# A change to a kernel

A Trainium2 kernel in raw Bass. Each change is traced through the code before it is run; then its result is given, and at the end why.

## The inputs

From the reference program:

~~~python
D_MODEL = 1024
BATCH = 1
SEQ = 512
DEPTH = 2
GRID_W = 64
CTX_LEN = 256
N_MIXERS = 2
N_A_LAYERS = (DEPTH + 1) // 2
N_B_LAYERS = DEPTH // 2
CHUNK = 64
EPS = 1e-6
N_MOD = 6
A_HEADS = 8
A_DK = D_MODEL // 16
A_DV = D_MODEL // 8
A_PROJ = 2 * A_HEADS * A_DK + 2 * A_HEADS * A_DV + 4 * A_HEADS
CONV_W = 5
B_HEADS = 8
B_DK = D_MODEL // B_HEADS
B_DV = D_MODEL // B_HEADS
B_PROJ = 2 * B_HEADS * B_DK + 2 * B_HEADS * B_DV
ROPE_BASE = 10000.0
N_EXPERTS = 16
EXPERT_FF = D_MODEL
CAPACITY_FACTOR = 2
DEPTH_2 = 1
MIX_WIDTH = D_MODEL
DA_HEADS = 4
DA_QK_DIM = 64
DA_V_DIM = 2 * DA_QK_DIM
DA_WIDTH = DA_HEADS * DA_V_DIM
GLA_HEADS = 4
GLA_V_DIM = 64
GLA_K_DIM = GLA_V_DIM // 2
GLA_WIDTH = GLA_HEADS * GLA_V_DIM
GLA_GATE_RANK = 16
GLA_GATE_NORM = 16.0
GLA_CHUNK = 64
POOL_WINDOWS = (2, 4, 8, 16)
POOL_GROUPS = 4
POOL_WIDTH = MIX_WIDTH - DA_WIDTH - GLA_WIDTH
POOL_GROUP_DIM = POOL_WIDTH // POOL_GROUPS
DA_Q_COLS = DA_HEADS * 2 * DA_QK_DIM
DA_V_COLS = DA_WIDTH
def setup_inputs(seed=0):
    out = dict(first_inputs(seed))
    for name, value in second_inputs(seed + 1).items():
        if name != "x":
            out[name + "_2"] = value
    return out
def setup_inputs(seed=0):
    import zlib
    import numpy as np
    out = dict(_drawn_inputs(seed))
    spreads = {}
    factors = {'norm_mix_g': 4.553,
     'norm_ffn_g': 4.888,
     'mlstm_conv_b': 8.0,
     'mlstm_igate_b': 8.0,
     'mlstm_head_norm_g': 5.833,
     'ret_group_norm_g': 8.0,
     'lambda_vecs_2': 5.166,
     'gla_gate_b_2': 5.596}
    for name, (base, spread) in spreads.items():
        noise = np.random.default_rng([zlib.crc32(name.encode()), seed]).standard_normal(out[name].shape)
        drawn = base * np.exp(spread * noise) if base else spread * noise
        out[name] = jnp.asarray(drawn.astype(out[name].dtype))
    for name, factor in factors.items():
        out[name] = (out[name] * factor).astype(out[name].dtype)
    return out
~~~

## The kernel

This version passes the check below. Parts that the changes do not touch are left out, as marked.

~~~python
from contextlib import ExitStack
import numpy as np
import concourse.bass as bass
from concourse import mybir
F32 = mybir.dt.float32
U32 = mybir.dt.uint32
ACT = mybir.ActivationFunctionType
ALU = mybir.AluOpType
AX_X = mybir.AxisListType.X
P = 128
D = 1024
KT = D // P
# ... lines 13 to 28 left out
GLA_HEADS, GLA_DK, GLA_DV, GLA_RANK, GLA_CHUNK = 4, 32, 64, 16, 64
# ... lines 30 to 44 left out
BOTH = ((0, LAT), (LAT, TOK))
LATENT = ((0, LAT),)
# ... lines 47 to 92 left out
    def squares(act, sig, c=None):
# ... lines 94 to 112 left out
class Feed:
    SLOTS = 4
    def __init__(self, nc, ctx, name, layers, slots=None):
        self.layers = layers
        self.first = [0]
        for w, _, _ in layers:
            self.first.append(self.first[-1] + w.shape[0])
# ... lines 120 to 123 left out
        self.sig = Signals(nc, name)
# ... lines 125 to 127 left out
    def place(self, g):
        layer = max(n for n in range(len(self.layers)) if self.first[n] <= g)
        return layer, g - self.first[layer]
    def chunks(self):
        return self.layers[self.at][0].shape[0]
    def slot(self, c):
        _, kt, cols = self.layers[self.at]
        return self.slots[:, (self.first[self.at] + c) % self.SLOTS, 0:kt * cols].rearrange("p (k n) -> p k n", k=kt)
    def fill(self, sp, free, limit=None):
        end = min(self.first[-1], self.first[self.at] + free + self.SLOTS, limit or self.first[-1])
# ... lines 138 to 143 left out
    def wait(self, eng, c):
        g = self.first[self.at] + c
# ... lines 146 to 154 left out
        self.K, self.dram, self.sig, self.parts = K, dram, sig, parts
        self.w = sb("ada_w", [P, KT, D])
        self.row = sb("ada_row", [P, D // 4])
        self.ps, self.ps_t = pb("ada_ps", [P, 512]), pb("ada_pst", [P, 512])
    def products(self, pe, n, landed):
        sig = self.sig
# ... lines 161 to 175 left out
        sig, K = self.sig, self.K
# ... lines 177 to 193 left out
class SideModulations(Modulations):
    PIECES = 4
    def __init__(self, nc, ctx, K, dram, sig, name, parts, room=None, blocks=None):
        sb = lambda n, s: ctx.enter_context(nc.sbuf_tensor(f"{name}_{n}", s, F32))
        self.K, self.dram, self.sig, self.parts = K, dram, sig, parts
# ... lines 199 to 201 left out
        self.bank = bank = ctx.enter_context(nc.psum_tensor(f"{name}_ada_ps", [P, 512], F32))
        self.ps, self.ps_t = bank[:, 0:256], bank[:, 256:512]
# ... lines 204 to 210 left out
        sig = self.sig
# ... lines 212 to 229 left out
class LateShift:
    CUTS = ((0, 4), (4, 6), (6, 8))
    def __init__(self, nc, K, dram, sixth, last):
        self.K, self.dram, self.sig, self.rooms = K, dram, Signals(nc, "late"), (sixth, last)
# ... lines 234 to 239 left out
    def borrow(self, row, bank):
        self.row, self.ps, self.ps_t = row, bank[:, 0:256], bank[:, 256:512]
    def tensor(self, pe):
        sig = self.sig
# ... lines 244 to 265 left out
def first_stage(nc, K, dram, prefetch):
    sig = Signals(nc, "first")
# ... lines 268 to 277 left out
                for n, (a, b) in enumerate(halves):
                    sp.dma_start(K.x[:, a:b], dram["x"][:, a:b]).then_inc(sig[f"x_{n}"], 16)
                sp.dma_start(K.ident[:], dram["ident"]).then_inc(sig["ident"], 16)
                for n, (a, b) in enumerate(halves):
                    sp.dma_start(mods.w[:, a:b], dram["ada_w"][0, 1][:, a:b]).then_inc(sig[f"w_{n}"], 16)
                prefetch(sp)
            @block.scalar
            def _(act):
                act.wait_ge(sig["vec"], 16)
                act.wait_ge(sig["cleared"], 1)
                for r, who in enumerate(("c", "c_ctx")):
                    ins = act.activation(K.cond[:, :, r], K.cols(who, KT), ACT.Silu)
                ins.then_inc(sig["cond"], 1)
                for k in range(KT):
                    if k % 4 == 0:
                        act.wait_ge(sig[f"x_{k // 4}"], 16)
                    act.activation(K.h[:, k], K.x[:, k], ACT.Square).then_inc(sig["squared"], 1)
                act.wait_ge(sig["summed"], 1)
                act.activation(K.sumsq[:], ps_q[:, 0:TOK], ACT.Copy).then_inc(sig["kept"], 1)
                act.wait_ge(sig["columns"], 1)
                act.activation(root, ps_c[:, 0:TT], ACT.Sqrt, bias=K.col("eps"), scale=1.0 / (32 * D)).then_inc(sig["root"], 1)
            @block.gpsimd
            def _(pool):
                pool.memset(K.ones[:], 1.0).then_inc(sig["ones"], 1)
            @block.tensor
            def _(pe):
                pe.wait_ge(sig["ones"], 1)
                for k in range(KT):
                    pe.wait_ge(sig["squared"], k + 1)
                    rows = slice(32 * (k % 4), 32 * (k % 4) + 32)
                    for a, b in BOTH:
                        mm = pe.matmul(ps_q[rows, a:b], K.ones[:, 0:32], K.h[:, k, a:b], start=(k < 4), stop=(k >= 4),
                                       skip_group_check=True)
                mm.then_inc(sig["summed"], 1)
                pe.wait_ge(sig["kept"], 1)
                for t in range(TT):
                    mm = pe.matmul(ps_c[:, t:t + 1], K.sumsq[:, t * P:(t + 1) * P], K.ones[:, 0:1], start=True, stop=True)
                mm.then_inc(sig["columns"], 1)
                pe.wait_ge(sig["cond"], 1)
                pe.wait_ge(sig["ident"], 16)
                mods.products(pe, 0, lambda k: pe.wait_ge(sig[f"w_{k // 4}"], 16) if k % 4 == 0 else None)
            @block.vector
            def _(dve):
                dve.memset(K.cond[:], 0.0).then_inc(sig["cleared"], 1)
                dve.wait_ge(sig["vec"], 16)
                dve.wait_ge(sig["root"], 1)
                dve.reciprocal(root, root)
                mods.evacuate(dve, 0)
    sig.release()
def seven(nc, K, dram, name, feed, rhs, sums, evacuate, make=True, by_token=False, mods=(), room=None, on_scalar=None,
          after=None, beside=None, limit=None, norm=None):
    _, kt, cols = feed.layers[feed.at]
    pair = by_token or cols == P
    half, hk = rhs.shape[2] // 2, kt // 2
    width = cols if pair else cols // 2
    groups = feed.chunks() // (2 if pair else 1)
    per = half // P if by_token else 1
    items = [(g, t) for g in range(groups) for t in range(per)]
    N = width if by_token else half
    sig = Signals(nc, name)
    beside = beside or {}
    T1, T2, T3, T4 = sums
    B = lambda j, i: rhs[:, j * hk:(j + 1) * hk, i * half:(i + 1) * half]
    def A(g, i, j):
        if pair:
            return feed.slot(2 * g + i)[:, j * hk:(j + 1) * hk, 0:width]
        return feed.slot(g)[:, j * hk:(j + 1) * hk, i * width:(i + 1) * width]
    def arrived(eng, g):
        for c in ((2 * g, 2 * g + 1) if pair else (g,)):
            feed.wait(eng, c)
    FIRST, LATER = (1, 2, 5, 6, 7, 3, 4), (1, 6, 5, 7, 2, 3, 4)
    order = lambda c: FIRST if c == 0 else LATER
    made = lambda c, p: 7 * c + order(c).index(p) + 1
    piece_at = ((1, 5, 9, 13), (21, 25, 29, 33)) if by_token else ((1, 3, 5, 8), (15, 17, 19, 22))
    piece_after = {divmod(at, 7): 4 * n + p for n in range(len(mods)) for p, at in enumerate(piece_at[n])}
    turned_in = {(3 * n + 2 if by_token else 2 * n + 1): n for n in range(len(mods))}
    with ExitStack() as ctx:
        S = ctx.enter_context(nc.sbuf_tensor(f"{name}_s", [P, 2, 3, hk, width], F32))
        keep = ctx.enter_context(nc.sbuf_tensor(f"{name}_keep", [P, 4, N], F32))
        first, fifth, U, V = (keep[:, n] for n in range(4))
# ... lines 358 to 363 stand in the diff
                norm.late.borrow(side.row, side.bank)
        with nc.Block() as block:
            @block.sync
            def _(sp):
                if "sync" in beside:
                    beside["sync"](sp, sig)
                feed.fill(sp, 0, limit)
                if side:
                    side.load(sp, 0)
                for c, (g, t) in enumerate(items):
                    if "sync_with" in beside:
                        beside["sync_with"](sp, c, lambda: sp.wait_ge(sig["product"], 7 * c))
                    for at in range(7):
                        m = piece_after.get((c, at))
                        if m is not None and m + 1 < 4 * len(mods):
                            side.load(sp, m + 1)
                    if t == per - 1 and feed.asked < (limit or feed.first[-1]):
                        sp.wait_ge(sig["product"], 7 * (c + 1))
                        feed.fill(sp, (g + 1) * (2 if pair else 1), limit)
            @block.gpsimd
            def _(pool):
                if "gpsimd" in beside:
                    beside["gpsimd"](pool, sig)
            @block.tensor
            def _(pe):
                if "tensor" in beside:
                    beside["tensor"](pe, sig)
                if norm:
                    norm.tensor(pe)
                for c, (g, t) in enumerate(items):
                    s1, s2, s4 = (S[:, g % 2, n] for n in range(3))
                    plan = {1: (0, A(g, 0, 0), B(0, 0), True), 6: (3, s2, T2, True), 5: (1, s1, T1, True),
                            7: (2, A(g, 1, 0), T3, True), 2: (0, A(g, 0, 1), B(1, 0), False),
                            3: (1, s4, B(1, 1), False), 4: (2, A(g, 1, 1), T4, False)}
                    for at, p in enumerate(order(c)):
                        b, w, x, begin = plan[p]
                        if p == 1:
                            arrived(pe, g)
                            if c >= 2:
                                pe.wait_ge(sig["c11"], c - 1)
                        elif p == 6:
                            pe.wait_ge(sig["s"], 4 * g + 3)
                            if make:
                                pe.wait_ge(sig["t"], 2)
                            if c >= 1:
                                pe.wait_ge(sig["u"], 2 * c - 1)
                        elif p == 5:
                            pe.wait_ge(sig["s"], 4 * g + 1)
                            if make:
                                pe.wait_ge(sig["t"], 1)
                            if c >= 2:
                                pe.wait_ge(sig["c12"], c - 1)
                        elif p == 7:
                            pe.wait_ge(sig["s"], 4 * g + 2)
                            if make:
# ... lines 419 to 425 stand in the diff
                            pe.wait_ge(sig["kept"], 2 * c + 2)
                        elif p == 4:
                            if make:
                                pe.wait_ge(sig["t"], 4)
                            pe.wait_ge(sig["c22"], c + 1)
                        for k in range(hk):
# ... lines 432 to 438 stand in the diff
                            side.piece(pe, piece_after[c, at])
                        if at == 5 and c in turned_in:
                            side.turn(pe, turned_in[c])
            @block.scalar
            def _(act):
                if norm:
                    norm.scalar(act)
                for c, (g, t) in enumerate(items):
# ... lines 447 to 452 stand in the diff
                        act.wait_ge(sig["u"], 2 * c)
                    act.activation(fifth, bank(c, 1), ACT.Copy).then_inc(sig["kept"], 1)
                    if on_scalar:
                        act.wait_ge(sig["product"], made(c, 2))
                        on_scalar(act, 2 * c, 0, half, bank(c, 0)).then_inc(sig["c11"], 1)
                    if "scalar" in beside:
                        beside["scalar"](act, sig, c)
            @block.vector
            def _(dve):
                step = Steps(dve, sig["dve"])
                def weight_sums(g):
                    arrived(dve, g)
                    if g >= 2:
                        dve.wait_ge(sig["product"], 7 * per * (g - 1))
                    s1, s2, s4 = (S[:, g % 2, n] for n in range(3))
                    dve.tensor_tensor(s1, A(g, 1, 0), A(g, 1, 1), ALU.add).then_inc(sig["s"], 1)
                    dve.tensor_tensor(A(g, 1, 0), A(g, 0, 0), A(g, 1, 0), ALU.subtract).then_inc(sig["s"], 1)
                    dve.wait_ge(sig["s"], 4 * g + 1)
                    dve.tensor_tensor(s2, s1, A(g, 0, 0), ALU.subtract).then_inc(sig["s"], 1)
                    dve.wait_ge(sig["s"], 4 * g + 3)
                    dve.tensor_tensor(s4, A(g, 0, 1), s2, ALU.subtract).then_inc(sig["s"], 1)
                if norm:
                    norm.vector(dve)
                    weight_sums(0)
                    norm.wait(dve, KT - 1)
                if make:
                    dve.tensor_tensor(T1, B(0, 1), B(0, 0), ALU.subtract).then_inc(sig["t"], 1)
                if not norm:
                    weight_sums(0)
                if make:
                    dve.wait_ge(sig["t"], 1)
                    dve.tensor_tensor(T2, B(1, 1), T1, ALU.subtract).then_inc(sig["t"], 1)
                    dve.tensor_tensor(T3, B(1, 1), B(0, 1), ALU.subtract).then_inc(sig["t"], 1)
                    dve.wait_ge(sig["t"], 2)
                    dve.tensor_tensor(T4, B(1, 0), T2, ALU.subtract).then_inc(sig["t"], 1)
                if "vector" in beside:
                    beside["vector"](dve, sig)
                for c, (g, t) in enumerate(items):
                    m = 2 * c
                    if by_token:
                        quads = {(0, 0): (t, 2 * g), (0, 1): (t + per, 2 * g), (1, 0): (t, 2 * g + 1), (1, 1): (t + per, 2 * g + 1)}
                    put = lambda i, k, psum, extra: (
                        evacuate(dve, step, *quads[i, k], psum, extra) if by_token else
                        evacuate(dve, step, m + i, k * half, (k + 1) * half, psum, extra))
                    dve.wait_ge(sig["product"], made(c, 6))
                    dve.wait_ge(sig["kept"], 2 * c + 1)
                    if c >= 1:
                        dve.wait_ge(sig["c21"], c)
                    dve.tensor_tensor(U, bank(c, 3), first, ALU.add).then_inc(sig["u"], 1)
                    dve.wait_ge(sig["kept"], 2 * c + 2)
                    dve.wait_ge(sig["u"], 2 * c + 1)
                    if c >= 1:
                        dve.wait_ge(sig["c22"], c)
                    dve.tensor_tensor(V, U, fifth, ALU.add).then_inc(sig["u"], 1)
                    dve.wait_ge(sig["u"], 2 * c + 2)
                    dve.wait_ge(sig["product"], made(c, 7))
                    put(1, 1, bank(c, 2), V).then_inc(sig["c22"], 1)
                    if c in turned_in:
                        side.keep_row(dve, turned_in[c])
                    if t == 0 and g + 1 < groups:
# ... lines 513 to 519 stand in the diff
                        side.finish(dve, turned_in[c])
                    dve.wait_ge(sig["product"], made(c, 4))
                    put(1, 0, bank(c, 2), U).then_inc(sig["c21"], 1)
                    if after:
                        after(dve, sig, c)
    feed.done()
    sig.release()
def four_sums(*rooms):
    out = []
    for room, n, half in rooms:
        for i in range(n):
            out.append(room[:, i * 4 * half:(i + 1) * 4 * half].rearrange("p (k t) -> p k t", k=4))
    return out
def tails(K):
    return [t[:, k:k + 4, LAT:TOK] for t in (K.x, K.h) for k in (0, 4)]
def silu_behind(out, width):
    def first(act, n, a, b, psum):
        return act.activation(out[:, n, a:b], psum, ACT.Silu)
    def others(act, sig, c):
        act.wait_ge(sig["c12"], c + 1)
        act.activation(out[:, 2 * c, width // 2:width], out[:, 2 * c, width // 2:width], ACT.Silu)
        act.wait_ge(sig["c21"], c + 1)
        act.activation(out[:, 2 * c + 1, 0:width], out[:, 2 * c + 1, 0:width], ACT.Silu)
    return first, others
def add_into(out):
    return lambda dve, step, n, a, b, psum, extra: plus(dve, out[:, n, a:b], psum, extra)
def plus(dve, out, psum, extra):
    if extra is None:
        return dve.tensor_copy(out, psum)
    return dve.tensor_tensor(out, psum, extra, ALU.add)
class Norm:
    def __init__(self, K, segments, gain, shift, given=False, late=None):
        self.K, self.segments, self.gain, self.shift, self.given, self.late = K, segments, gain, shift, given, late
        self.tiles = segments[-1][1] // P
    def begin(self, nc, ctx, sig, name, ps, columns):
        self.sig, self.ps, self.columns = sig, ps, columns
        sb = lambda n, s: ctx.enter_context(nc.sbuf_tensor(f"{name}_{n}", s, F32))
        self.root = sb("norm_root", [P, TT])
        self.diag = self.K.sumsq[:].rearrange("p (t i) -> p t i", i=P)
    def wait(self, eng, k):
        eng.wait_ge(self.sig["normed"], k + 1)
    def tensor(self, pe):
        K, sig = self.K, self.sig
        if not self.given:
            for t in range(self.tiles):
                mm = pe.matmul(self.columns[:, t:t + 1], K.sumsq[:, t * P:(t + 1) * P], K.ones[:, 0:1], start=True, stop=True)
            mm.then_inc(sig["norm_summed"], 1)
        pe.wait_ge(sig["norm_diag"], 1)
        for a, b in self.segments:
            mm = pe.matmul(self.ps[:, a:b], K.ones[:], self.K.sumsq[:, a:b], start=True, stop=True)
        mm.then_inc(sig["norm_spread"], 1)
        if self.late:
            self.late.tensor(pe)
    def scalar(self, act, meanwhile=None):
        K, sig = self.K, self.sig
        if not self.given:
            act.wait_ge(sig["norm_summed"], 1)
            act.activation(self.root[:, 0:self.tiles], self.columns[:, 0:self.tiles], ACT.Sqrt, bias=K.col("eps"),
                           scale=1.0 / D).then_inc(sig["norm_root"], 1)
        if meanwhile:
            meanwhile()
        if self.late:
            act.wait_ge(self.late.sig["made"], 1)
        if self.shift:
            for k in range(KT):
                act.wait_ge(sig["scaled"], k + 1)
                for r, (a, b) in enumerate(self.segments):
                    ins = act.activation(K.h[:, k, a:b], K.h[:, k, a:b], ACT.Identity, bias=self.shift(r, k))
                ins.then_inc(sig["normed"], 1)
    def vector(self, dve):
        K, sig, n = self.K, self.sig, self.tiles
        inverse = K.total[:, 0:n, 0]
        if not self.given:
            inverse = self.root[:, 0:n]
            dve.wait_ge(sig["norm_root"], 1)
            dve.reciprocal(inverse, inverse).then_inc(sig["norm_inverse"], 1)
            dve.wait_ge(sig["norm_inverse"], 1)
        dve.tensor_tensor(self.diag[:, 0:n], K.ident[:].unsqueeze(1).to_broadcast([P, n, P]),
                          inverse.unsqueeze(2).to_broadcast([P, n, P]), ALU.mult).then_inc(sig["norm_diag"], 1)
        dve.wait_ge(sig["norm_spread"], 1)
# ... lines 600 to 608 left out
class DoubleNorm:
    def __init__(self, K, once):
        self.K, self.once = K, once
    def begin(self, nc, ctx, sig, name, ps, columns):
        self.sig, self.ps = sig, ps
# ... lines 614 to 624 left out
        K, sig = self.K, self.sig
# ... lines 626 to 630 left out
        K, sig = self.K, self.sig
# ... lines 632 to 647 left out
def modulated_norm(K, layer, part, segments, given=False, late=None):
    return Norm(K, segments, lambda r, k: K.gain[:, layer, part, r, k, :],
                lambda r, k: K.mod[:, layer, r, 3 * part * KT + k, :], given, late)
# ... lines 651 to 682 left out
    sig = Signals(nc, name)
# ... lines 684 to 879 left out
        self.sig = Signals(nc, f"moe{layer}")
# ... lines 881 to 922 left out
def experts_stage(nc, K, dram, layer, segments, W):
# ... lines 924 to 934 left out
    with ExitStack() as ctx:
# ... lines 936 to 941 left out
        sig = W.sig
# ... lines 943 to 956 left out
        with ExitStack() as sub:
# ... lines 958 to 995 left out
            BANKS, DOWN_BANKS = 7, (2 * DOWN, 2 * DOWN + 1)
            bank = lambda u: (6 + u) % BANKS
# ... lines 998 to 1002 left out
            with nc.Block() as block:
# ... lines 1004 to 1028 left out
                def _(pe):
# ... lines 1030 to 1042 left out
                    def spread_result(batch, result, which, place, begin, done):
                        r = units[batch[0]][0]
                        groups = range(streams[r][2] // GROUP, streams[r][3] // GROUP)
                        for g in groups:
                            for u in batch:
                                dt = units[u][1]
                                quad = slice(32 * (dt // 2), 32 * (dt // 2) + 32)
                                mm = pe.matmul(ps[:, place(u), 0:span(u)], result[quad, g, (dt % 2) * P:(dt % 2 + 1) * P],
                                               onehot[quad, which, g, 0:span(u)], start=(begin and g == groups[0]),
# ... lines 1052 to 1054 left out
                    def add_last(batch):
# ... lines 1056 to 1058 left out
                        spread_result(batch, last_y, LAST % 2, bank, True, "turned")
# ... lines 1060 to 1155 left out
                def _(dve):
# ... lines 1157 to 1201 left out
                    for e in range(EXPERTS):
# ... lines 1203 to 1220 left out
                        elif e == LATE:
# ... lines 1222 to 1224 left out
                        elif e < LATE:
# ... lines 1226 to 1237 left out
                    for u in range(len(units)):
# ... lines 1239 to 1241 left out
                        add(u, bank(u)).then_inc(sig["summed"], 1)
# ... lines 1243 to 1260 left out
    ps = ctx.enter_context(nc.psum_tensor("gates_ps", [P, 1024], F32))
# ... lines 1262 to 1343 left out
def mlstm_values(nc, K, dram, feed, qk, v, o, gate_rows, gate_tok, gate_w, gate_w_landed, chunks, o_slots):
# ... lines 1345 to 1347 left out
    sig = Signals(nc, "v")
# ... lines 1349 to 1353 left out
    with ExitStack() as ctx:
# ... lines 1355 to 1357 left out
        ps = ctx.enter_context(nc.psum_tensor("v_ps", [P, 3, 512], F32))
        product = lambda u: ps[:, u % BUFFERS].rearrange("p (m n) -> p m n", m=2)
        with nc.Block() as block:
            @block.sync
            def _(sp):
                sp.dma_start(chunks["mask"][:], dram["mask"]).then_inc(chunks["sig"]["mask"], 16)
                feed.fill(sp, 0, feed.first[feed.at + 1])
# ... lines 1365 to 1432 left out
def convolve(K, qk, conv, dve, sig, c, before=0):
# ... lines 1434 to 1457 left out
    sig = chunks["sig"]
# ... lines 1459 to 1470 left out
    sig, E = chunks["sig"], chunks["E"]
# ... lines 1472 to 1478 left out
    sig, W = chunks["sig"], chunks["W"]
# ... lines 1480 to 1483 left out
def mlstm_attention(nc, K, dram, qk, v, o, gate_room, gate_tok, feed, o_slots, chunks):
    sig, E, W, decay = (chunks[n] for n in ("sig", "E", "W", "decay"))
# ... lines 1486 to 1489 left out
    with ExitStack() as ctx:
# ... lines 1491 to 1516 left out
        with nc.Block() as block:
            @block.sync
            def _(sp):
# ... lines 1520 to 1529 left out
                for c in range(2):
                    sp.wait_ge(sig["o_made"], 4 * (c + 3))
                    feed.fill(sp, 0, feed.first[feed.at] + c + 1)
# ... lines 1533 to 1641 left out
            def _(act):
                def first(h, q):
# ... lines 1644 to 1647 left out
                    ins.then_inc(sig["first"], 1)
# ... lines 1649 to 1672 left out
                for h in range(HEADS + 1):
# ... lines 1674 to 1678 left out
                    if h < HEADS:
                        first(h, 0)
# ... lines 1681 to 1686 left out
                    if h < HEADS:
                        first(h, 1)
# ... lines 1689 to 1694 left out
                    if h < HEADS:
                        first(h, 2)
# ... lines 1697 to 1702 left out
            def _(dve):
# ... lines 1704 to 1749 left out
                def second(h, q):
                    n = unit(h, q)
                    dve.wait_ge(sig["r"], n + 1)
                    dve.wait_ge(sig["first"], n + 1)
                    for b in range(2):
                        yv = y[h][:, 2 * q + b]
                        ins = dve.scalar_tensor_tensor(yv, out(n)[:, b, 1, 0:DV], r[:, n % 2, b, 1:2], yv, ALU.mult, ALU.add)
                    ins.then_inc(sig["normed"], 1)
# ... lines 1758 to 1772 left out
                for h in range(HEADS + 3):
                    if h >= 3:
                        scale_y(h - 3)
                    if h < HEADS:
                        invert(h, 0)
                        second(h, 0)
# ... lines 1779 to 1786 left out
                    if h < HEADS:
                        second(h, 1)
# ... lines 1789 to 1796 left out
                    if h < HEADS:
                        second(h, 2)
# ... lines 1799 to 1833 left out
def mlstm_projections(nc, K, dram, feed, qk, v, o, gate_room, gate_w, gate_w_landed):
    with ExitStack() as ctx:
# ... lines 1836 to 1842 left out
        with ExitStack() as early:
# ... lines 1844 to 1858 left out
            def convolve_now(dve, sig, c):
                if c == 0:
                    dve.wait_ge(sig["padded"], 1)
                if c < ROUNDS - 1:
                    for quad in ("c11", "c12", "c21", "c22"):
# ... lines 1864 to 1869 left out
            seven(nc, K, dram, "qk", feed, K.h, halves, evacuate, mods=[(0, 2), (0, 3)], after=convolve_now,
                  norm=modulated_norm(K, 0, 0, BOTH, given=True, late=late),
                  beside={"scalar": silu, "vector": clear, "sync": load_gates})
            late.sig.release()
class Rope:
# ... lines 1875 to 1913 left out
    def turn_q(self, q):
        def work(dve, sig, c):
# ... lines 1916 to 1919 left out
            elif c < 3:
# ... lines 1921 to 1923 left out
def retention_layer(nc, K, dram, W):
    SCALE = DV ** -0.5
    NL, NC = 7 * P, 5 * P
    with ExitStack() as ctx:
# ... lines 1928 to 1936 left out
        seven(nc, K, dram, "rk", feed, K.h, halves, add_into(k),
              norm=modulated_norm(K, 1, 0, BOTH, given=True))
# ... lines 1939 to 1942 left out
        with ExitStack() as sub:
# ... lines 1944 to 1946 left out
            first, others = silu_behind(g, LAT)
            seven(nc, K, dram, "rg", feed, latents, tails(K), add_into(g), make=False, on_scalar=first, after=rope.turn_q(q),
                  beside={"gpsimd": rope.load_q(q), "scalar": others}, limit=feed.first[4] + 2)
        sig = Signals(nc, "ret")
# ... lines 1951 to 2099 left out
def hybrid_tables(nc, ctx, dram, mixed):
    sb = lambda n, s: ctx.enter_context(nc.sbuf_tensor(f"hyt_{n}", s, F32))
    NB = 5 * P
# ... lines 2103 to 2121 left out
def hybrid_mixers(nc, K, dram, feed, f, v, mixed, T, sig):
    H, C, PAD = DA_HEADS, GLA_CHUNK, 16
    N, W, NB = LAT // C, GLA_HEADS * GLA_DV, 5 * P
    units = [(h, i) for h in range(H) for i in (range(LT) if h < H - 1 else reversed(range(LT)))]
    NUM = len(units)
    with ExitStack() as ctx:
# ... lines 2128 to 2134 left out
        b, to_end, decay = sb("b", [P, LAT]), sb("to_end", [P, LAT]), sb("decay", [P, N])
        ua, ub = sb("ua", [P, 2, PAD + LAT]), sb("ub", [P, 2, PAD + LAT])
        ps = ctx.enter_context(nc.psum_tensor("hym_ps", [P, 8, 512], F32))
# ... lines 2138 to 2149 left out
        with nc.Block() as block:
            @block.sync
            def _(sp):
# ... lines 2153 to 2159 left out
                for c in range(3):
                    if feed.asked < feed.first[-1]:
# ... lines 2162 to 2164 left out
            def _(pe):
# ... lines 2166 to 2221 left out
                def linear_scores(h):
                    if h == 1:
                        pe.wait_ge(sig["k_tok"], 1)
                    elif h >= 2:
# ... lines 2226 to 2239 left out
                def pool_product(t):
# ... lines 2241 to 2243 left out
                    pe.wait_ge(sig["grown"], N - 1 + t)
# ... lines 2245 to 2328 left out
                for u in range(NUM + 2):
# ... lines 2330 to 2333 left out
                    elif u == 4:
                        turn_k()
                    elif u == 5:
                        linear_scores(1)
                    elif u == 6:
                        linear_scores(3)
                    elif u < 10:
                        outer(2 * (u - 7) + 1)
                    elif u == 10:
                        outer(7)
                    elif u == 11:
                        pool_product(1)
                    elif u == 12:
# ... lines 2347 to 2351 left out
                    elif u == 4:
                        linear_scores(0)
                    elif u == 5:
                        linear_scores(2)
                    elif u < 10:
                        outer(2 * (u - 6))
                    elif u == 10:
                        pool_product(0)
                    elif u == 11:
                        linear_mix(0)
                    elif u == 14:
# ... lines 2363 to 2495 left out
            def _(dve):
# ... lines 2497 to 2502 left out
                def decays():
                    step(dve.tensor_tensor_scan(b[:], T["keep"][:], z[:], 0.0, ALU.mult, ALU.add))
                    dve.tensor_tensor(by_chunk(to_end), by_chunk(b)[:, :, C - 1:C].to_broadcast([P, N, C]), by_chunk(b),
# ... lines 2506 to 2516 left out
                def grow(n):
                    dve.wait_ge(sig["outer"], n + 1)
                    dve.tensor_tensor(grown[:, n % 2], ps[:, (n + 1) % 2, 0:W], T["heads"][:], ALU.mult).then_inc(sig["grown"], 1)
                    if n + 1 < N:
# ... lines 2521 to 2557 left out
                for u, (h, i) in enumerate(units):
# ... lines 2559 to 2572 left out
                    elif u == 1:
                        decays()
                    elif u == 3:
# ... lines 2576 to 2578 left out
                    elif u == 4:
                        mask(0)
                    elif u == 5:
                        mask(1)
                        mask(2)
                    elif u == 6:
                        mask(3)
                        grow(0)
                    elif 7 <= u < 10:
                        grow(2 * (u - 7) + 1)
                        grow(2 * (u - 6))
                    elif u == 10:
                        grow(7)
                        dve.sem_inc(sig["states"], 1)
                    elif u == 13:
# ... lines 2594 to 2633 left out
def hybrid_block(nc, K, dram, out):
# ... lines 2635 to 2640 left out
    with ExitStack() as ctx:
# ... lines 2642 to 2646 left out
        sig = Signals(nc, "hym")
# ... lines 2648 to 2651 left out
        seven(nc, K, dram, "hin", feed, latents, tails(K), add_into(f), after=finish_x, norm=DoubleNorm(K, once),
# ... lines 2653 to 2659 left out
    with ExitStack() as ctx:
        feed = Feed(nc, ctx, "feed_f", [(dram["ffn_gate"], KT, CHUNK_COLS), (dram["ffn_up"], KT, CHUNK_COLS),
                                        (dram["ffn_down"], FT, P)])
        ff = ctx.enter_context(nc.sbuf_tensor("ff", [P, FT, LAT], F32))
        product = ctx.enter_context(nc.sbuf_tensor("ff_product", [P, 4, LAT // 2], F32))
        first, others = silu_behind(ff, LAT)
        seven(nc, K, dram, "ffg", feed, latents, tails(K), add_into(ff), on_scalar=first, beside={"scalar": others},
              norm=Norm(K, LATENT, lambda r, k: K.col("ffn_norm_g", k), None))
# ... lines 2668 to 2689 left out
def program(nc, dram, out):
    with ExitStack() as ctx:
        K = Kept(nc, ctx)
        with nc.sbuf_tensor("room0", [P, sum(MLSTM_ROOMS)], F32) as room:
            W = Experts(nc, K, dram, 0, room[:], 13)
            mlstm_layer(nc, K, dram, W)
            experts_stage(nc, K, dram, 0, BOTH, W)
        with nc.sbuf_tensor("room1", [P, sum(RETENTION_ROOMS)], F32) as room:
            W = Experts(nc, K, dram, 1, room[:], 15)
# ... lines 2699 to 2837 left out
~~~

## The check

Each version is built for the chip and then run in the instruction-level simulator with its race detector on. The run must end, and the outputs must be finite and agree with the reference within bounds. A version can fail by a data race, a semaphore race, a deadlock, NaN or inf, wrong values, a read of memory that it has not written, or a refusal by the build. The simulator fills memory that was never written with NaN and refuses most reads of bytes that still belong to an earlier tile.

## Change 1, to the kernel above

~~~diff
--- before.py
+++ after.py
@@ -358,6 +358,8 @@
         ps = ctx.enter_context(nc.psum_tensor(f"{name}_ps", [P, 7, 512], F32))
         side = SideModulations(nc, ctx, K, dram, sig, name, mods, room) if mods else None
         bank = lambda c, n: ps[:, 6 if n == 3 else 3 * (c % 2) + n, 0:N]
+        apart = isinstance(norm, Norm) and norm.given
+        second = lambda c: ps[:, 5, 0:N] if apart and c == 0 else bank(c, 0)
         if norm:
             norm.begin(nc, ctx, sig, name, ps[:, 3:5].rearrange("p b n -> p (b n)"), ps[:, 5])
             if isinstance(norm, Norm) and norm.late:
@@ -419,7 +421,9 @@
                                 pe.wait_ge(sig["t"], 3)
                             if c >= 2:
                                 pe.wait_ge(sig["c21"], c - 1)
-                        elif p == 2:
+                            elif c == 1 and apart:
+                                pe.wait_ge(sig["c11"], 1)
+                        elif p == 2 and not (apart and c == 0):
                             pe.wait_ge(sig["kept"], 2 * c + 1)
                         elif p == 3:
                             pe.wait_ge(sig["s"], 4 * g + 4)
@@ -432,7 +436,8 @@
                             if norm and c == 0 and p in (1, 2):
                                 norm.wait(pe, k if p == 1 else hk + k)
                             lhs, mov = (x[:, k, t * P:(t + 1) * P], w[:, k]) if by_token else (w[:, k], x[:, k])
-                            mm = pe.matmul(bank(c, b), lhs, mov, start=(begin and k == 0), stop=(k == hk - 1),
+                            mm = pe.matmul(second(c) if p == 2 else bank(c, b), lhs, mov,
+                                           start=((begin or p == 2 and apart and c == 0) and k == 0), stop=(k == hk - 1),
                                            skip_group_check=True)
                         mm.then_inc(sig["product"], 1)
                         if (c, at) in piece_after:
@@ -447,6 +452,8 @@
                     act.wait_ge(sig["product"], made(c, 1))
                     if c >= 1:
                         act.wait_ge(sig["u"], 2 * c - 1)
+                    if c == 1 and apart:
+                        act.wait_ge(sig["c11"], 1)
                     act.activation(first, bank(c, 0), ACT.Copy).then_inc(sig["kept"], 1)
                     act.wait_ge(sig["product"], made(c, 5))
                     if c >= 1:
@@ -513,7 +520,7 @@
                         weight_sums(g + 1)
                     if not on_scalar:
                         dve.wait_ge(sig["product"], made(c, 2))
-                        put(0, 0, bank(c, 0), None).then_inc(sig["c11"], 1)
+                        put(0, 0, second(c), first if apart and c == 0 else None).then_inc(sig["c11"], 1)
                     dve.wait_ge(sig["product"], made(c, 3))
                     put(0, 1, bank(c, 1), U).then_inc(sig["c12"], 1)
                     if c in turned_in:
~~~

### Trace

1. The hunks, in order.
 - Setup: `apart` is true only for a `Norm` with `given`. `second(c)` is PSUM bank 5 when `apart and c == 0`, otherwise `bank(c, 0)`.
 - Tensor queue, product 7: when c = 1 and `apart`, a wait for `c11` >= 1.
 - Tensor queue, product 2: the wait `kept >= 2c+1` is dropped for c = 0 under `apart`.
 - Matmul: product 2 writes `second(c)`; with `apart` and c = 0 its first k has `start=True`.
 - Scalar queue: at c = 1 under `apart`, a wait for `c11` >= 1 before the copy into `first`.
 - Vector queue: the (0,0) quadrant reads `second(c)`, with `first` as `extra` at c = 0 under `apart`.

2. Which calls change? Among the printed calls, "qk" and "rk" pass `modulated_norm(..., given=True)`. "rg" passes no norm, so `isinstance(None, Norm)` is false and `norm.given` is not evaluated. "hin" passes `DoubleNorm`, also false. "ffg" uses `Norm` with `given` False. The on_scalar path reads `bank(c, 0)` rather than `second(c)`; the printed on_scalar calls, "rg" and "ffg", are not `apart`, so the mismatch is never reached there.

3. Bank map. `bank(c, n)` gives 3*(c%2)+n, or 6 for n = 3. Trip c = 0 uses banks 0, 1, 2 and 6; c = 1 uses 3, 4, 5 and 6; c = 2 returns to 0, 1, 2. The new product 2 of c = 0 therefore goes to the bank that c = 1 uses as `bank(1, 2)`, the target of its products 7 and 4.

4. Does the norm still hold bank 5 then? `norm.begin` takes banks 3 and 4 as `ps` and bank 5 as `columns`. In `Norm.tensor` the columns are written only under `if not self.given`, and `Norm.scalar` reads them only under the same test. With `given`, bank 5 is idle. The spread matmuls go to `self.ps[:, a:b]` over the segments, inside the 1024 columns of banks 3 and 4. `late` borrows `side.bank`, a separate tensor. Nobody else holds bank 5 at c = 0.

5. Accumulation bits. The plan gives product 2 `begin` False. The new expression groups as `(begin or (p == 2 and apart and c == 0)) and k == 0`, true at k = 0 only. The Trainium skill's PSUM page says a matmul with first_mm clears the bank's bits and overwrites, so bank 5 starts fresh whatever it held; k = 1..hk-1 accumulate. Bank 0 then holds product 1 alone. Products 1 and 2 summed are needed for C11: the vector engine adds `first`, the saved product 1, to bank 5. The algebra is kept.

6. Product order at c = 0 is FIRST = (1, 2, 5, 6, 7, 3, 4). Without the `kept` wait, product 2 can run while the scalar engine copies bank 0. They use banks 0 and 5, so neither shared data nor a bank collision arises. The next writes go to banks 1, 6 and 2. Product 3 returns to bank 1 after `kept >= 2`; product 4 returns to bank 2 after `c22 >= 1`. Those guards remain.

7. Did the dropped wait also protect a later use of bank 0? The next write there is product 1 of c = 2, which waits `c11 >= 1`. The vector engine reaches that increment only after its own `wait_ge(sig["kept"], 1)`, so the scalar read has finished.

8. Can c = 1 overwrite bank 5 before it is read? LATER = (1, 6, 5, 7, 2, 3, 4). Product 7 is the first writer of bank 5 in that trip, and it now waits `c11 >= 1`, set on completion of the c = 0 put that reads bank 5. The condition is `if c >= 2 ... elif c == 1 and apart`, and the elif belongs to the c test, not to `if make`. Product 4 of c = 1 follows on the same queue. At c = 3 the old `c21 >= 2` guard is ordered after everything before it on the vector queue. Closed.

9. Lifetime of `first`. Formerly its last reader at c = 0 was the U addition, guarded by `u >= 1`. Now the (0,0) put is a later reader. The scalar engine's c = 1 copy waits both `u >= 1` and `c11 >= 1`, so the overwrite follows the read. At c = 2 the old `u >= 3` is enough, since the c = 1 put passes None and does not read `first`.

10. Visibility of `first` to the new reader. The vector engine waits `kept >= 1` before U and again `kept >= 2` before V, both ahead of the put. It also waits `product >= made(0, 2)` = 7*0 + 1 + 1 = 2, the increment of product 2's last matmul. Both inputs have landed.

11. Legality. `plus` issues `tensor_tensor(out, psum, extra, ADD)`: one PSUM input and one SBUF input, within the rule of at most one PSUM tensor input for VectorE. `first` is [P, N], the same as `ps[:, 5, 0:N]`. The "qk" `evacuate` body is left out, but it already receives extras of this shape for columns 0:half through `put(1, 0, ..., U)` and for even rows through `put(0, 1, ..., U)`.

12. Deadlock? Tensor c = 1 product 7 and scalar c = 1 both need `c11` = 1. Before it the vector queue needs `kept` 1 and 2 (scalar c = 0), products up to 5 (made(0, 7) = 5, tensor c = 0) and `weight_sums(1)`, which needs only arrival of group 1 since g < 2. `turned_in` starts at c = 1 (or 2 by token), so `keep_row` is not in trip 0. Nothing there waits for tensor or scalar work of c = 1 after the new waits. No cycle.

13. Semaphores. `c11` has one incrementer here, the vector queue. The added waits use value 1 and reset nothing. `product` is still raised by the tensor queue in order, and `kept` only by the scalar queue.

14. Could an earlier product 2 let `side.piece` at (0, 1) run over the bank borrowed by `late`? Product 2 still calls `norm.wait(pe, hk + k)`, up to `normed` = 8, and those scalar increments come after `late.sig["made"]` when `late` is set. What raises `made` is left out, but that link is unchanged.

15. Weighing. The riskiest new access is product 2 in bank 5, against product 7 of c = 1; the `c11 >= 1` wait on the tensor queue closes it. The second is the longer life of `first`, closed by the matching scalar wait. No fault stands; the change should pass.

Verdict before the run: it passes the check (chance of passing: 94 in 100).

### Result

The version passed the check. It also gave the right result on a Trainium2 chip.

## Why change 1 passed

A near version failed with a data race:

~~~text
RaceCondition: Single-core race (core 0)
WRITE(qk_keep) without proper synchronization with prior op READ(qk_keep) which is DVE instruction #47, but this WRITE is only synchronized with DVE instructions through #42.
Prior Instruction I-636 : DVE TensorTensor wait:S[qk_product]>=2 out=[dt.float32@room0_set+2306:[[29024, 128], [1, 384]]] in=[dt.float32@qk_ps_set+2560:[[3584, 128], [1, 384]], dt.float32@qk_keep_set:[[1536, 128], [1, 384]]] op=AluOpType.add  update:S[qk_c11]++1
[cut]
~~~

From that version to this one:

~~~diff
--- before.py
+++ after.py
@@ -422,4 +422,6 @@
                             if c >= 2:
                                 pe.wait_ge(sig["c21"], c - 1)
+                            elif c == 1 and apart:
+                                pe.wait_ge(sig["c11"], 1)
                         elif p == 2 and not (apart and c == 0):
                             pe.wait_ge(sig["kept"], 2 * c + 1)
@@ -451,4 +453,6 @@
                     if c >= 1:
                         act.wait_ge(sig["u"], 2 * c - 1)
+                    if c == 1 and apart:
+                        act.wait_ge(sig["c11"], 1)
                     act.activation(first, bank(c, 0), ACT.Copy).then_inc(sig["kept"], 1)
                     act.wait_ge(sig["product"], made(c, 5))
~~~

Under `apart`, the (0,0) quadrant of trip 0 is formed by `put(0, 0, second(c), first if apart and c == 0 else None)`, so `first`, a slice of `keep`, gains a reader later than the U addition. The scalar queue rewrites it in trip 1 with `act.activation(first, bank(c, 0), ACT.Copy)`. The older wait there, `act.wait_ge(sig["u"], 2 * c - 1)`, is met at `u` = 1, by the U addition, before the new reader. The line that keeps it right is `if c == 1 and apart: act.wait_ge(sig["c11"], 1)`.

The near version lacks it. Its message names a WRITE to `qk_keep` against DVE instruction #47, ordered only through #42. I-636 waits `qk_product` >= 2, reads PSUM at column 2560 = 5 * 512, bank 5, together with `qk_keep`, and increments `qk_c11`: it is that put. The `keep` operand starts at offset 0, which is `first`; the scalar copy is its only writer, and from trip 2 on that copy waits `u` >= 3, so the write is the trip-1 copy.

The other added wait, before product 7 of trip 1, guards bank 5 against the same put, since `bank(1, 2)` is bank 5. The run stops at the `keep` race, so an overwrite of bank 5 without that wait is not run. The deciding rule is in the code and message: a write by one engine must be ordered after another engine's last read of the same bytes.

The trace in hindsight. The forecast was right. Step 9 decided it, with step 8 for bank 5: `u` alone does not cover the new reader, `c11` does. Recounted: made(0, 2) = 2, made(0, 7) = 5, bank 5 = `bank(1, 2)`, `normed` = 8. In step 8, product 7 of c = 3 waits `c21` >= 2, which is c - 1 = 2. Step 11 rested on the left-out `evacuate` of "qk", and step 14 on left-out lines of `late`; the result settles both for the simulator, and the chip run gave the right result.

To carry over. When a saved buffer gains a later reader, check that the next trip's overwrite waits for something that covers that reader; and when a product moves to another PSUM bank, check the next trip's first writer of that bank.
